# A change to a kernel

A Trainium2 kernel in raw Bass. Each change is traced through the code before it is run; then its result is given, and at the end why.

## The inputs

From the reference program:

~~~python
D_MODEL = 1024
BATCH = 1
SEQ = 512
DEPTH = 1
DEC_BATCH = 1
DEC_SEQ = 64
PAST_LEN = 512
CHUNK = 64
Q_BLOCK = 128
EPS = 1e-6
R_HEADS = 4
R_DK = 128
R_DV = 2 * R_DK
ROPE_BASE = 10000.0
D_HEADS = 4
D_DH = 128
D_DV = 2 * D_DH
R_QK_W = R_HEADS * R_DK
R_V_W = R_HEADS * R_DV
D_QK_W = D_HEADS * 2 * D_DH
D_V_W = D_HEADS * D_DV
SPLITS = (R_QK_W, R_QK_W, R_V_W, R_V_W, D_QK_W, D_QK_W, D_V_W, D_MODEL, D_MODEL)
SPLIT_POINTS = tuple(int(s) for s in np.cumsum(SPLITS)[:-1])
IN_W = int(sum(SPLITS))
N_GROUPS = 4
EXP_PER_GROUP = 4
N_EXPERTS = N_GROUPS * EXP_PER_GROUP
TOP_K = 2
D_FF = 512
kernel_name = "hybrid_retention_diffattn_hmoe_stream_step"
F32 = jnp.float32
_drawn_inputs = setup_inputs
def setup_inputs(seed: int = 0) -> dict:
    key = jax.random.key(seed)
    ks = jax.random.split(key, 32)
    nrm = lambda k, shape, scale: jax.random.normal(k, shape, F32) * scale
    gain = lambda k, shape: 1.0 + 0.02 * jax.random.normal(k, shape, F32)
    L = DEPTH
    return {
        "x_prompt": nrm(ks[0], (BATCH, SEQ, D_MODEL), 1.0),
        "x_sample": nrm(ks[1], (DEC_BATCH, DEC_SEQ, D_MODEL), 1.0),
        "cache_k": nrm(ks[2], (L, DEC_BATCH, PAST_LEN, D_HEADS, 2 * D_DH), 1.0),
        "cache_v": nrm(ks[3], (L, DEC_BATCH, PAST_LEN, D_HEADS, D_DV), 1.0),
        "state_ret": nrm(ks[4], (L, DEC_BATCH, R_HEADS, R_DK, R_DV), 1.0),
        "g_mix": gain(ks[5], (L, D_MODEL)),
        "w_in": nrm(ks[6], (L, D_MODEL, IN_W), D_MODEL ** -0.5),
        "g_q": gain(ks[7], (L, D_DH)),
        "g_k": gain(ks[8], (L, D_DH)),
        "lambda_q1": nrm(ks[9], (L, D_DH), 0.1),
        "lambda_k1": nrm(ks[10], (L, D_DH), 0.1),
        "lambda_q2": nrm(ks[11], (L, D_DH), 0.1),
        "lambda_k2": nrm(ks[12], (L, D_DH), 0.1),
        "g_ret": gain(ks[13], (L, R_DV)),
        "w_ret_o": nrm(ks[14], (L, R_V_W, D_MODEL), R_V_W ** -0.5),
        "g_sub": gain(ks[15], (L, D_DV)),
        "w_diff_o": nrm(ks[16], (L, D_V_W, D_MODEL), D_V_W ** -0.5),
        "w_out": nrm(ks[17], (L, D_MODEL, D_MODEL), D_MODEL ** -0.5),
        "g_ffn": gain(ks[18], (L, D_MODEL)),
        "w_group": nrm(ks[19], (L, D_MODEL, N_GROUPS), D_MODEL ** -0.5),
        "b_group": nrm(ks[20], (L, N_GROUPS), 0.01),
        "w_expert": nrm(ks[21], (L, D_MODEL, N_EXPERTS), D_MODEL ** -0.5),
        "b_expert": nrm(ks[22], (L, N_EXPERTS), 0.01),
        "w_gate": nrm(ks[23], (L, N_EXPERTS, D_MODEL, D_FF), D_MODEL ** -0.5),
        "w_up": nrm(ks[24], (L, N_EXPERTS, D_MODEL, D_FF), D_MODEL ** -0.5),
        "w_down": nrm(ks[25], (L, N_EXPERTS, D_FF, D_MODEL), D_FF ** -0.5),
    }
def setup_inputs(seed=0):
    import zlib
    import numpy as np
    out = dict(_drawn_inputs(seed))
    spreads = {}
    factors = {'g_k': 2.703,
     'g_ret': 2.899,
     'g_sub': 7.526,
     'b_group': 18.273,
     'b_expert': 16.227,
     'g_ffn': 3.097}
    for name, (base, spread) in spreads.items():
        noise = np.random.default_rng([zlib.crc32(name.encode()), seed]).standard_normal(out[name].shape)
        drawn = base * np.exp(spread * noise) if base else spread * noise
        out[name] = __import__('jax').numpy.asarray(drawn.astype(out[name].dtype))
    for name, factor in factors.items():
        out[name] = (out[name] * factor).astype(out[name].dtype)
    return out
~~~

## The kernel

This version passes the check below. Parts that the changes do not touch are left out, as marked.

~~~python
import math
import numpy as np
import concourse.bass as bass
from concourse import mybir
P = 128
D_MODEL = 1024
PROMPT = 512
SAMPLE = 64
PAST = 512
CHUNK = 64
TT = 5
PT = PROMPT // P
# ... lines 13 to 15 left out
H = 4
DK = 128
DV = 256
IN_W = 8192
KC = D_MODEL // P
COLS = 512
NE, NG, EPG = 16, 4, 4
# ... lines 23 to 26 left out
ORDER = (0, PT, 1, 2, 3)
# ... lines 28 to 33 left out
IN_CHUNKS = IN_W // COLS
OUT_CHUNKS = 3 * D_MODEL // COLS
CHUNKS = IN_CHUNKS + OUT_CHUNKS
PURE = 8
BPC = D_MODEL * COLS // P // BLK
# ... lines 39 to 89 left out
def build(nc, a, o):
# ... lines 91 to 108 left out
    fold = after("fold", [SAMPLE, COLS], f32)
# ... lines 110 to 127 left out
    stat = after("stat", [P, 5, TT, H], f32)
# ... lines 129 to 133 left out
    stage = [at(f"stage{i}", [P, TT, COLS], f32, stage_at[i]) for i in range(3)]
# ... lines 135 to 141 left out
    sq_tmp = after("sq_tmp", [P, COLS], f32)
# ... lines 143 to 179 left out
    gate = [at(f"gate{i}", [P, TT, COLS], f32, gate_at[i]) for i in range(5)]
    gffn = at("gffn", [P, D_MODEL], f32, X + 40960)
    md, x2 = od, ro
# ... lines 183 to 222 left out
    y_exp = (y_exp0, y_exp1)
# ... lines 224 to 232 left out
    ps = nc.alloc_psum_tensor("ps", [P, 8, COLS], f32)
    psf = ps[:, :, :].rearrange("p b c -> p (b c)")
    def scratch(name, rows, cols):
        return nc.dram_tensor(name, (rows, cols), f32, kind="Internal").ap()
    z = {"q": scratch("z_q", ROWS, D_MODEL), "rq": scratch("z_rq", ROWS, COLS), "rk": scratch("z_rk", ROWS, COLS),
# ... lines 238 to 275 left out
    p_ready, p_evacuated = sem("p_ready"), sem("p_evacuated")
    wrs_ready, x2_squared, x2_rooted = sem("wrs_ready"), sem("x2_squared"), sem("x2_rooted")
# ... lines 278 to 280 left out
    row_ready, dispatched, meta_ready = sem("row_ready"), sem("dispatched"), sem("meta_ready")
    x_loaded = [sem("x_loaded0"), sem("x_loaded1")]
    slots_ready, onehot_ready = sem("slots_ready"), sem("onehot_ready")
    sample_kept, rows_a_in = sem("sample_kept"), sem("rows_a_in")
    x_tr, xhi_ready, xlo_ready = sem("x_tr"), sem("xhi_ready"), sem("xlo_ready")
    silu_ready, act_ready = sem("silu_ready"), sem("act_ready")
    a_tr, ahi_ready, alo_ready = sem("a_tr"), sem("ahi_ready"), sem("alo_ready")
    y_evac, y_scattered = sem("y_evac"), [sem("y_scattered0"), sem("y_scattered1")]
    y_half_ready, y_half_landed = sem("y_half_ready"), sem("y_half_landed")
    def chunk_block(n):
# ... lines 291 to 293 left out
        else:
            p, j = divmod(c - IN_CHUNKS, 2)
            w, c0 = a[("w_diff_o", "w_ret_o", "w_out")[p]][0], j * COLS
        return w[half * 512:(half + 1) * 512, c0:c0 + COLS].rearrange("(k p) c -> p k c", p=P)
# ... lines 298 to 312 left out
    def hi_of(i, q):
        return hi_slots[HI_ORDER[expert_block(i, q) % SPL]]
# ... lines 315 to 321 left out
    def dense_hi(act, n):
        act.wait_ge(raw_full[dense_raw(n)], 16 * (n // WR + 1 if n < LAST else 1))
        if n >= LAST:
            act.wait_ge(p_evacuated, TT * (3 + n - LAST))
# ... lines 326 to 332 left out
    def split_hi(act, j, i, q):
# ... lines 334 to 341 left out
        nc.scalar.copy(hi_of(i, q), raw_of(i, q)).then_inc(hi_ready, 1)
# ... lines 343 to 354 left out
    def split_lo(dve, j, i, q):
        dve.wait_ge(hi_ready, number(j, i, q) + 1)
        nc.vector.tensor_tensor(lo_of(i, q), raw_of(i, q), hi_of(i, q).bitcast(f32),
# ... lines 358 to 363 left out
    def out_unit(x, t):
        return TT * x + t if x < 4 else 4 * TT + 2 * ORDER.index(t) + x - 4
    def wait_out(eng, x, t):
        if x < 4:
            wait_product(eng, p_ready, IN_CHUNKS, IN_CHUNKS + x, t)
        elif t != ORDER[-1]:
            eng.wait_ge(p_ready, 4 * (TT - 1) + 2 * ORDER.index(t) + x - 3)
        else:
            eng.wait_ge(blocks_used, BPC * (IN_CHUNKS + x + 1))
    def x2_done(t):
        return out_unit(5, t) + 1
    def product(out, s_h, s_l, w_h, w_l, first, last):
        nc.tensor.matmul(out, s_h, w_h, start=first, stop=False)
        nc.tensor.matmul(out, s_l, w_h, start=False, stop=False)
        return nc.tensor.matmul(out, s_h, w_l, start=False, stop=last)
# ... lines 379 to 393 left out
    def value_parts(h, t, cached):
        if cached:
            return vc_tok[:, t, :], vc_hi[:, t, :], vc_lo[:, t, :]
        rows = slice(0, P if t < PT else SAMPLE)
# ... lines 398 to 403 left out
    def scores_view(g):
# ... lines 405 to 407 left out
        return psf[:, 2 * COLS:2 * COLS + 2 * (PAST + SAMPLE)].rearrange("p (m c) -> p m c", m=2)
    def source_unit(s, t):
        return 2 * TT * s + 2 * (ORDER.index(t) if s == 4 else t)
# ... lines 411 to 415 left out
    def _(sp):
        def dense_load(n):
            if n == LAST:
                sp.wait_ge(state_stored, 32 * H)
            elif n > LAST:
                sp.wait_ge(src_ready, 3 * TT)
            elif n >= WR:
                sp.wait_ge(blocks_used, n - WR + 1)
            sp.dma_start(raw_slots[dense_raw(n)].rearrange("p (k c) -> p k c", k=4), chunk_block(n))\
                .then_inc(raw_full[dense_raw(n)], 16)
        def load_x(t):
            sp.dma_start(x_tok[:, t, :], a["x_prompt"][0, t * P:(t + 1) * P, :]).then_inc(x_in[t], 16)
        load_x(0)
        sp.dma_start(gmix[:, :], a["g_mix"][0].partition_broadcast(P)).then_inc(gmix_in, 16)
        dense_load(0)
        sp.dma_start(gen[:, :], a["c_gen"]).then_inc(gen_in, 16)
        load_x(1)
        dense_load(1)
        load_x(2)
        load_x(3)
        sp.dma_start(x_tok[0:SAMPLE, PT, :], a["x_sample"][0]).then_inc(x_in[PT], 16)
        for n in range(2, N0):
            dense_load(n)
            g = n - FILL_AT
            if 0 <= g < NG:
                e = EPG * g
                sp.dma_start(x_slots[e * CAP:(e + EPG) * CAP, :].rearrange("(e c) x -> c e x", e=EPG)[0:P, :, :],
                             a["c_empty"][g % 2].unsqueeze(1).to_broadcast([P, EPG, XW])).then_inc(slots_empty, 16)
            elif g == NG:
                both = a["c_empty"].rearrange("s p x -> (s p) x")
                sp.dma_start(x_slots[PAD:PAD + 2 * P, :], both).then_inc(slots_empty, 16)
                sp.dma_start(y_dram[SINK:SINK + 2 * P, :], both[:, 0:D_MODEL]).then_inc(y_init, 16)
        def expert_load(j, i, q, e, kind, part):
            m = expert_block(i, q)
            if j is None and m < RAW:
                if m < 2:
                    sp.wait_ge(blocks_used, LAST - 2)
                elif m < WR + 2:
                    sp.wait_ge(blocks_used, LAST - 1 + m - 2)
                elif m == 6:
                    sp.wait_ge(p_evacuated, TT * OUT_CHUNKS - 1)
                elif m == 7:
                    sp.wait_ge(p_evacuated, TT * OUT_CHUNKS)
# ... lines 459 to 466 stand in the diff
            if kind == "w_down":
                src = w[e, part * 256:(part + 1) * 256, :].rearrange("(p k) c -> p k c", p=P)
                dst = raw_of(i, q).rearrange("p (k c) -> p k c", k=2)
            else:
                src = w[e, part * 512:(part + 1) * 512, :].rearrange("(p k) c -> p k c", p=P)
                dst = raw_of(i, q).rearrange("p (k c) -> p k c", k=4)
            sp.dma_start(dst, src).then_inc(full_of(i, q), 16)
        def keep_x2(t):
            sp.wait_ge(p_evacuated, x2_done(t))
            sp.dma_start(y_dram[t * P:(t + 1) * P, :], x2[:, t, :]).then_inc(sample_kept if t == PT else y_init, 16)
        def expert_pass(j):
            for i in range(NE):
                for q, (kind, part) in enumerate((("w_up", 0), ("w_up", 1), ("w_gate", 0), ("w_gate", 1))):
                    if j is None and i == 0 and q == 2:
                        for t in ORDER[:PT]:
                            keep_x2(t)
                    expert_load(j, i, q if i else 2 + q, i, kind, part)
                if j is None and i == 0:
                    keep_x2(ORDER[PT])
                for part in range(2 if i else 0):
                    expert_load(j, i, 4 + part, i - 1, "w_down", part)
            for part in range(2):
                expert_load(j, NE, part, NE - 1, "w_down", part)
        expert_pass(None)
        sp.wait_ge(npass_ready, 1)
        passes = sp.value_load(npass[0:1, 0:1], min_val=1, max_val=TT)
        with sp.If(passes > 1):
            with sp.Fori(1, passes) as j:
                expert_pass(j)
    @block.gpsimd
    def _(pool):
        own = Steps(pool, pool_step)
        dma = pool.dma_start
        pool.wait_ge(x_in[PT], 16)
        dma(rot[:, :, :, :], a["c_rot"].rearrange("p (a t c) -> p a t c", a=4, t=TT)).then_inc(rot_in, 16)
        dma(gq[:, :], a["g_q"][0].partition_broadcast(P)).then_inc(rot_in, 16)
# ... lines 503 to 530 left out
        def load_gate(kind, half, i):
            c0 = half * COLS
            if kind == "x":
                dma(gate[i][:, 0:PT, :], tiles(a["x_prompt"][0], c0, c0 + COLS, 0, PT)).then_inc(gate_in[i], 16)
                dma(gate[i][0:SAMPLE, PT, :], a["x_sample"][0][:, c0:c0 + COLS]).then_inc(gate_in[i], 16)
            else:
                dma(gate[i][:, :, :], tiles(z[kind], c0, c0 + COLS)).then_inc(gate_in[i], 16)
        for c, (kind, _, c0) in enumerate(SECTION[0:PURE]):
# ... lines 539 to 544 left out
            if c in DVE_CHUNKS:
                pool.wait_ge(z_staged, DVE_CHUNKS.index(c) + 1)
            else:
                pool.wait_ge(z_evacuated, TT * (c + 1))
            if kind in "kv":
                dma(tiles(z[kind], c0, c0 + COLS, 0, PT), stage[c % 3][:, 0:PT, :]).then_inc(stage_stored[c % 3], 16)
                dma(z[kind][PROMPT:REAL, c0:c0 + COLS], stage[c % 3][0:SAMPLE, PT, :])\
                    .then_inc(stage_stored[c % 3], 16)
            else:
                dma(tiles(z[kind], c0, c0 + COLS), stage[c % 3][:, :, :]).then_inc(stage_stored[c % 3], 16)
# ... lines 555 to 560 left out
        for u in range(TT * PURE, TT * IN_CHUNKS):
# ... lines 562 to 618 left out
            dma(z[kind][t * P:(t + 1) * P, c0:c0 + COLS], ring[:, t, :]).then_inc(ring_stored[t], 16)
# ... lines 620 to 638 left out
        pool.wait_ge(p_evacuated, TT)
        load_gate("x", 0, 0)
        pool.wait_ge(p_evacuated, 2 * TT)
        load_gate("x", 1, 1)
        pool.wait_ge(slots_empty, 16 * (NG + 1))
        for n, t in enumerate(ORDER):
            rows = P if t < PT else SAMPLE
            if n == TT - 2:
                pool.wait_ge(dispatched, 16 * 2 * n)
# ... lines 648 to 652 left out
            for k in range(2):
                pool.indirect_dma_start(out=x_slots,
                                        out_offset=bass.IndirectOffsetOnAxis(ap=dest[0:rows, t, k:k + 1], axis=0),
                                        in_=rows_out[0:rows, t, :], in_offset=None).then_inc(dispatched, 16)
        pool.wait_ge(dispatched, 16 * 2 * TT)
        def load_rows(j, i):
            if j == 0:
                dma(x_exp[i % 2][:, :], x_slots[CAP * EXPERT[i]:CAP * EXPERT[i] + P, :]).then_inc(x_loaded[i % 2], 16)
            else:
                pool.indirect_dma_start(out=x_exp[i % 2][:, :], out_offset=None, in_=x_slots,
                                        in_offset=bass.IndirectOffsetOnAxis(ap=slot_at[:, EXPERT[i]:EXPERT[i] + 1], axis=0))\
                    .then_inc(x_loaded[i % 2], 16)
        def scatter(i, e):
            pool.wait_ge(y_evac, 2 * (e + 1))
            if e >= 2:
                pool.wait_ge(y_scattered[i % 2], 16 * (e // 2))
            pool.indirect_dma_start(out=y_dram, out_offset=bass.IndirectOffsetOnAxis(ap=s_idx[:, i:i + 1], axis=0),
                                    in_=y_exp[i % 2][:, :], in_offset=None, compute_op=ALU.add)\
                .then_inc(y_scattered[i % 2], 16)
        def scatter_half(c, e, landed):
            pool.wait_ge(y_evac, 2 * e + c + 1)
            pool.wait_ge(y_scattered[(NE - 1) % 2], 16 * (e // 2))
            pool.indirect_dma_start(out=y_dram.rearrange("r (c x) -> (r c) x", c=2),
                                    out_offset=bass.IndirectOffsetOnAxis(ap=s_half[:, c:c + 1], axis=0),
                                    in_=y_exp[(NE - 1) % 2][:, c * COLS:(c + 1) * COLS], in_offset=None,
                                    compute_op=ALU.add).then_inc(landed, 16)
        def expert_pass(j):
# ... lines 680 to 682 left out
            if j == 0:
                pool.wait_ge(x_tr, 2)
# ... lines 685 to 691 left out
            for i in range(NE):
                if i + 2 < NE:
                    pool.wait_ge(x_tr, 2 * (e0 + i + 1))
# ... lines 695 to 715 left out
    def _(act):
        own = Steps(act, act_step)
        roots = [0]
        def root():
            roots[0] += 1
            act.wait_ge(ms_ready, roots[0])
            nc.scalar.activation(stat[:, 2, :, :], stat[:, 1, :, :], ACT.Sqrt).then_inc(rms_ready, 1)
        def lower_half(bank):
            nc.scalar.copy(fold[:, :], ps[SAMPLE:P, bank, :]).then_inc(fold_ready, 1)
        def source_hi(s, t):
            rows = P if t < PT else SAMPLE
            for half in range(2):
                u = source_unit(s, t) + half
                act.wait_ge(src_transposed, u + 1)
                nc.scalar.copy(s_hi[:, 4 * half:4 * half + 4, t * P:t * P + rows],
                               ps[:, source_bank(u), :].rearrange("p (k c) -> p k c", k=4)[:, :, 0:rows])\
                    .then_inc(shi_ready, 1)
        def square_x(t):
# ... lines 734 to 736 left out
            nc.scalar.activation(sq_x[:, :], x_tok[:, t, :], ACT.Square,
                                 accum_out=stat[:, 0, t, 0:1]).then_inc(x_squared, 1)
        dense_hi(act, 0)
        source_hi(0, 0)
# ... lines 741 to 743 left out
        source_hi(0, 1)
# ... lines 745 to 747 left out
        source_hi(0, 2)
        square_x(4)
        source_hi(0, 3)
        root()
        source_hi(0, 4)
        act.wait_ge(x_squared, TT)
        act.wait_ge(x_scaled, 1)
        def evacuate_z(c, t):
            u = TT * c + t
            kind = SECTION[c][0]
            func = {"rg": ACT.Silu, "gr": ACT.Sigmoid}.get(kind, ACT.Copy)
# ... lines 759 to 789 left out
            hb, key = h % 2, ("head", h, k)
            bank = small_bank(key)
            if k < 6:
                m, part = divmod(k, 3)
                evacuate(key, [((kT[hb][:, m, 0:PROMPT], kT[hb][:, m, PROMPT:PROMPT + PAST],
                                 qT[hb][:, m, 0:PROMPT])[part], bank)])
            else:
                evacuate(key, [(kT[hb][:, :, PROMPT + PAST:KEYS],
                                bank[:, 0:2 * SAMPLE].rearrange("p (m c) -> p m c", m=2)),
                               (qT[hb][:, :, PROMPT:ROWS], bank[:, P:3 * P].rearrange("p (m c) -> p m c", m=2))])
        def mixed_part(u):
            n = min(u % TT + 1, PT)
            key = ("mix", u, 0)
            evacuate(key, [(aT_hi[:, 0:n, :], small_bank(key)[:, 0:n * P].rearrange("p (k c) -> p k c", k=n))])
            if u % TT == PT:
                key = ("mix", u, 1)
                evacuate(key, [(aT_hi[0:SAMPLE, PT, :], small_bank(key)[0:SAMPLE, 0:P])])
        def ret_prompt(h):
            if h:
                act.wait_ge(qint_ready, h)
            evacuate(("ret", h, 0), [(rqT[:, 0:PROMPT], small_bank(("ret", h, 0)))])
            evacuate(("ret", h, 1), [(rkT[:, 0:PROMPT], small_bank(("ret", h, 1)))])
        def ret_sample(h):
            bank = small_bank(("ret", h, 2))
            evacuate(("ret", h, 2), [(rqT[:, PROMPT:ROWS], bank[:, 0:P]), (rkT[:, PROMPT:ROWS], bank[:, P:2 * P])])
        def square_o(u):
            h, t = divmod(u, TT)
            act.wait_ge(o_copied, u + 1)
            if u:
                act.wait_ge(o_squared, u)
            nc.scalar.activation(sq_att[:, :], od[:, t, h * DV:(h + 1) * DV], ACT.Square,
                                 accum_out=stat[:, 0, t, h:h + 1]).then_inc(o_squared, 1)
        def square_ro(u):
            h, t = divmod(u, TT)
            act.wait_ge(ro_copied, u + 1)
            if u:
# ... lines 826 to 836 stand in the diff
            rows = slice(0, P if t < PT else SAMPLE)
            act.wait_ge(top_ready, ORDER.index(t) + 1)
            nc.scalar.activation(g_exp[rows, :], lt[rows, 0:NG], ACT.Exp, bias=neg_top[rows, 0:1],
                                 accum_out=g_sum[rows, 0:1])
            nc.scalar.activation(ratio[rows, 0:1], top[rows, 2:3], ACT.Exp, bias=neg_top[rows, 1:2])\
                .then_inc(exps_ready, 1)
        def open_gate(half):
            act.wait_ge(gate_in[half], 16)
            nc.scalar.activation(gate[half][:, :, :], gate[half][:, :, :], ACT.Sigmoid).then_inc(gate_opened, 1)
        for c in range(PURE):
            kind = SECTION[c][0]
            for t in range(TT):
                if c == PURE - 1 and t == 1:
                    act.wait_ge(lam_dots, 1)
                    nc.scalar.activation(lam[:, 2:4], lam[:, 0:2], ACT.Exp).then_inc(lam_exps, 1)
                if c == PURE - 2 and t >= 2:
                    for k in ((0, 1, 2), (3, 4), (5, 6))[t - 2]:
                        if k == 0:
                            act.wait_ge(x_squared, TT)
                        head_part(0, k)
                    if t == 2:
                        dense_hi(act, 2 * c + 2)
                evacuate_z(c, t)
                if t == 2 or t == 1 and c != PURE - 2:
                    dense_hi(act, 2 * c + 1 + t)
            if kind in ("k", "q"):
                root()
        def values_hi(h, t):
            act.wait_ge(v_in[h % 2], 32 * (h // 2 + 1))
            if h and t == 0:
                act.wait_ge(av_ready, TT * h - 1)
            for k, cached in V_TILES[t]:
                if k == PT and h:
                    act.wait_ge(av_ready, TT * h)
                if cached:
                    act.wait_ge(vc_in, 16 * (h + 1))
                src, hi, _ = value_parts(h, k, cached)
                nc.scalar.copy(hi, src).then_inc(vhi_ready, 1)
        for g in range(UNITS):
# ... lines 876 to 883 left out
            for m in range(2):
                nc.scalar.activation(prob[:, m, 0:width], scores_view(g)[:, m, :], ACT.Exp,
                                     bias=neg_max[:, g, m:m + 1], scale=SC,
                                     accum_out=sums[:, g, m:m + 1]).then_inc(exp_ready, 1)
# ... lines 888 to 900 left out
        for r in range(UNITS):
# ... lines 902 to 910 left out
            if r == 2:
                root()
            if r == UNITS - 1:
                open_gate(0)
            evacuate_z(c, t)
            if r < 2:
                square_o(UNITS - 2 + r)
            if r >= 1:
                square_ro(r - 1)
            if r >= 16:
                source_hi(1, r - 16)
        square_ro(UNITS - 1)
        source_hi(1, PT)
        root()
        def lower_half_of(x):
            wait_out(act, x, PT)
            if x == 0:
                act.wait_ge(z_evacuated, TT * IN_CHUNKS)
            else:
                act.wait_ge(p_evacuated, TT * x if x < 5 else out_unit(4, PT) + 1)
            lower_half(out_unit(x, PT) % 2)
        for x in range(4):
            c = IN_CHUNKS + x
            for t in range(TT):
                if t in (1, 2):
                    dense_hi(act, 2 * c + 1 + t)
                if x == 0 and t == 3:
                    open_gate(1)
                if x == 3 and t == 3:
                    dense_hi(act, LAST)
                if x % 2 == 1 and t >= 1:
                    source_hi(2 + x // 2, t - 1)
                if x == 2 and t == 0:
                    source_hi(2, PT)
            lower_half_of(x)
        dense_hi(act, LAST + 1)
# ... lines 947 to 954 stand in the diff
            if n in (2, 3):
                split_hi(act, 0, 0, n)
# ... lines 957 to 962 stand in the diff
        split_hi(act, 0, 0, 5)
        def x_parts(i, e):
            for half in range(2):
                act.wait_ge(x_tr, 2 * e + half + 1)
                if isinstance(e, int) and e == 1 and half == 1:
                    act.wait_ge(blocks_used, number(0, 0, 6))
                nc.scalar.copy(x_hi[:, 4 * half:4 * half + 4, :],
                               ps[:, rows_bank(e, half), :].rearrange("p (k c) -> p k c", k=4)).then_inc(xhi_ready, 1)
        def gate_silu(j, i, e):
            act.wait_ge(blocks_used, number(j, i, 4 if not isinstance(i, int) or i > 0 else 6))
            nc.scalar.activation(silu[:, :], ps[:, gate_bank(e), :], ACT.Silu).then_inc(silu_ready, 1)
        def act_hi(i, e):
            act.wait_ge(a_tr, e + 1)
            nc.scalar.copy(a_parts(i)[0], ps[:, 4, :].rearrange("p (k c) -> p k c", k=FK)).then_inc(ahi_ready, 1)
        def weigh(j, i, step, q_end):
            e = NE * j + i
            if i == NE - 1:
                act.wait_ge(y_half_ready, j + 1)
            else:
                act.wait_ge(blocks_used, number(j, step, q_end))
            act.wait_ge(meta_ready, e + 1)
            if not isinstance(e, int) or e >= 2:
                act.wait_ge(y_scattered[i % 2], 16 * (NE // 2 * j + i // 2))
# ... lines 986 to 992 stand in the diff
            act_hi(i - 1, e - 1)
            for q in (6, 7) if last else (6, 7, 8):
                split_hi(act, j, i, q)
            gate_silu(j, i, e)
            if not last:
                x_parts(i + 1, e + 1)
                for q in (9, 10, 11):
                    split_hi(act, j, i, q)
            if last:
                act_hi(i, e)
            weigh(j, i - 1, i, 6)
        def expert_pass(j):
            if isinstance(j, int):
                x_parts(0, NE * j)
                for q in (6, 7, 8, 9):
                    split_hi(act, j, 0, q)
                x_parts(1, NE * j + 1)
                gate_silu(j, 0, NE * j)
                for q in (10, 11):
                    split_hi(act, j, 0, q)
            else:
                for q in range(2, 8):
                    split_hi(act, j, 0, q)
                x_parts(0, NE * j)
                for q in (8, 9, 10):
                    split_hi(act, j, 0, q)
                gate_silu(j, 0, NE * j)
                x_parts(1, NE * j + 1)
                split_hi(act, j, 0, 11)
            for i in range(1, NE - 1):
                step(j, i)
            step(j, NE - 1, last=True)
            weigh(j, NE - 1, NE, 2)
        expert_pass(0)
        act.wait_ge(npass_ready, 1)
        passes = act.value_load(npass[0:1, 0:1], min_val=1, max_val=TT)
# ... lines 1029 to 1032 left out
    def _(dve):
        own = Steps(dve, dve_step)
        v = nc.vector
        roots = [0]
        def ask_root(src, count):
            roots[0] += 1
            v.tensor_scalar(stat[:, 1, :, :], src, 1.0 / count, EPS, ALU.mult, ALU.add).then_inc(ms_ready, 1)
        def take_root():
            dve.wait_ge(rms_ready, roots[0])
            own(v.reciprocal(stat[:, 3, :, :], stat[:, 2, :, :]))
        def source_lo(s, t):
            for half in range(2):
                u = source_unit(s, t) + half
                dve.wait_ge(shi_ready, u + 1)
                ks, rows = slice(4 * half, 4 * half + 4), P if t < PT else SAMPLE
# ... lines 1048 to 1056 left out
        own(v.memset(stat[:, :, :, :], 1.0))
# ... lines 1058 to 1079 left out
        ask_root(stat[:, 0, :, :], D_MODEL)
        dve.wait_ge(rms_ready, roots[0])
        v.reciprocal(x_rstd[:, :], stat[:, 2, :, 0]).then_inc(x_scaled, 1)
# ... lines 1083 to 1089 left out
        def normed_heads(c):
# ... lines 1091 to 1093 left out
            rstd = stat[:, 3, :, :].rearrange("p t (h o) -> p (t h) o", o=1).to_broadcast([P, TT * H, DK])
# ... lines 1095 to 1104 left out
        for c, (kind, _, _) in enumerate(SECTION[0:PURE]):
            zc = stage[c % 3][:, :, :]
            if c in DVE_CHUNKS[1:]:
                dve.wait_ge(z_staged, DVE_CHUNKS.index(c))
            if c == PURE - 1:
                lambdas()
            for t in range(TT):
                if t == PT:
                    sum_dense(c)
                if kind in ("k", "q"):
                    dve.wait_ge(z_evacuated, TT * c + t + 1)
                    own(v.tensor_tensor(sq_tmp[:, :], zc[:, t, :], zc[:, t, :], ALU.mult))
                    own(v.tensor_reduce(stat[:, 0, t, :], sq_tmp[:, :].rearrange("p (h c) -> p h c", h=4),
                                        AX.X, ALU.add))
                if kind in ("rq", "rk"):
# ... lines 1120 to 1131 left out
                    last = v.tensor_tensor(x_b, rot_tmp[:, 2], rot_tmp[:, 3], ALU.add)
# ... lines 1133 to 1138 left out
            if kind in ("k", "q"):
                ask_root(stat[:, 0, :, :], DK)
# ... lines 1141 to 1189 left out
        def head_norm(dst, t, gain):
            for h in range(H):
                part = dst[:, t, h * DV:(h + 1) * DV]
                ins = v.scalar_tensor_tensor(part, part, stat[:, 3, t, h:h + 1], gain[:, :], ALU.mult, ALU.mult)
# ... lines 1194 to 1219 left out
        for r in range(UNITS):
# ... lines 1221 to 1238 left out
            if r == 2:
                dve.wait_ge(o_squared, UNITS)
                ask_root(stat[:, 0, :, :], DV)
            if r == 3:
                take_root()
                own(v.tensor_scalar(stat[:, 3, :, :], stat[:, 3, :, :], 1.0 - LAM_INIT, None, ALU.mult))
# ... lines 1245 to 1259 left out
        ask_root(stat[:, 4, :, :], DV)
        def gated_ro(t):
            for ins in head_norm(ro, t, gret):
                own(ins)
            for k in range(2):
                dve.wait_ge(gate_in[2 + k], 16)
                part = ro[:, t, k * COLS:(k + 1) * COLS]
# ... lines 1267 to 1286 left out
        def evacuate_out(x, t):
# ... lines 1288 to 1294 left out
            rows, cols = slice(0, P if t < PT else SAMPLE), slice(k * COLS, (k + 1) * COLS)
            g_t, out = gate_x[rows, t, :], md[rows, t, cols]
            product_t = ps[rows, out_unit(x, t) % 2, :] if t < PT else fold[:, :]
            if p == 0:
                v.tensor_tensor(out, product_t, g_t, ALU.mult).then_inc(p_evacuated, 1)
            elif p == 1:
                own(v.tensor_tensor(g_t, product_t, g_t, ALU.mult))
                v.tensor_tensor(out, out, g_t, ALU.add).then_inc(p_evacuated, 1)
            else:
                v.tensor_tensor(x2[rows, t, cols], product_t, g_t, ALU.add).then_inc(p_evacuated, 1)
# ... lines 1305 to 1322 left out
        def rows_of_tile(t):
            rows = slice(0, P if t < PT else SAMPLE)
            v.scalar_tensor_tensor(rows_out[rows, t, 0:D_MODEL], x2[rows, t, :], x2_rms[rows, 1, t:t + 1],
                                   gffn[rows, :], ALU.mult, ALU.mult)
        def root_of_tile(t):
            rows = slice(0, P if t < PT else SAMPLE)
            dve.wait_ge(x2_rooted, ORDER.index(t) + 1)
            own(v.reciprocal(x2_rms[rows, 1, t:t + 1], x2_rms[rows, 0, t:t + 1]))
        def choose(t):
            rows = slice(0, P if t < PT else SAMPLE)
            rstd, got = x2_rms[rows, 1, t:t + 1], ps[:, 2, t * 2 * NR:(t + 1) * 2 * NR]
            dve.wait_ge(logits_ready, ORDER.index(t) + 1)
# ... lines 1335 to 1360 left out
        def place_rows(t):
            rows = slice(0, P if t < PT else SAMPLE)
            w_out = rows_out[rows, t, D_MODEL + 1:D_MODEL + 1 + NE]
            dve.wait_ge(pos_ready, ORDER.index(t) + 1)
            own(v.tensor_tensor(place[rows, :], ps[rows, 7, t * NE:(t + 1) * NE], base16[rows, :], ALU.add))
            n = ORDER.index(t) - (TT - 2)
# ... lines 1367 to 1374 left out
            dve.wait_ge(exps_ready, ORDER.index(t) + 1)
# ... lines 1376 to 1429 left out
        def x_parts(i, e):
            for half in range(2):
# ... lines 1432 to 1434 left out
                part = slice(4 * half, 4 * half + 4)
# ... lines 1436 to 1445 left out
        def step(j, i, last=False):
# ... lines 1447 to 1456 left out
        before = [own.n]
        def expert_pass(j):
# ... lines 1459 to 1462 left out
            if isinstance(j, int):
# ... lines 1464 to 1468 left out
                dve.wait_ge(x_loaded[0], 16)
# ... lines 1470 to 1485 left out
        before[0] = own.n
# ... lines 1487 to 1491 left out
    def _(pe):
# ... lines 1493 to 1505 left out
        def dense(s, c, t, ready, within=None):
# ... lines 1507 to 1510 left out
            if u >= 2:
                if u < TT * IN_CHUNKS + 2:
                    pe.wait_ge(z_evacuated, u - 1)
                else:
                    pe.wait_ge(p_evacuated, u - TT * IN_CHUNKS - 1)
            bank, rows = ps[:, u % 2, :], slice(t * P, (t + 1) * P)
            for k in range(KC):
                half, kk = divmod(k, 4)
                n, cols = BPC * c + half, slice(kk * COLS, (kk + 1) * COLS)
                w_h, w_l = hi_slots[dense_hi_at(n)][:, cols], lo_slots[dense_raw(n)][:, cols]
                if t == 0 and kk == 0:
                    pe.wait_ge(lo_ready, n + 1)
                if t < PT:
                    last = product(bank, s_hi[:, k, rows], s_lo[:, k, rows], w_h, w_l, k == 0, k == KC - 1)
# ... lines 1525 to 1533 left out
        def transposes(key, parts):
            if small_n[key] >= 2:
                pe.wait_ge(tr_evacuated, small_n[key] - 1)
                ahead = small[small_n[key] - 2]
                if ahead in mixes:
                    pe.wait_ge(mix_low, mixes.index(ahead) + 1)
# ... lines 1540 to 1546 left out
        def head_part(h, k):
            if k == 0:
                pe.wait_ge(kq_in, 64 * (h + 1))
            if k < 6:
                m, part = divmod(k, 3)
                cols = slice(m * DK, (m + 1) * DK)
                transposes(("head", h, k), four(lambda t: (k_tok, kc_tok, q_tok)[part][:, t, cols]))
# ... lines 1554 to 1564 left out
        def scores(g):
# ... lines 1566 to 1570 left out
            base = 2 * COLS
            for m in range(2):
# ... lines 1573 to 1576 left out
                else:
                    first, width = base + m * (PAST + SAMPLE), PAST + SAMPLE
                    cut = COLS - first % COLS
                    mm(psf[:, first:first + cut], q, kT[hb][:, m, PROMPT:PROMPT + cut], start=True, stop=True)
                    last = mm(psf[:, first + cut:first + width], q, kT[hb][:, m, PROMPT + cut:KEYS],
# ... lines 1582 to 1590 left out
        def weighted_values(u):
# ... lines 1592 to 1595 left out
            pe.wait_ge(mix_low, mixes.index(("mix", u, mix_uses(u) - 1)) + 1)
            out = ps[:, 7, 0:DV]
            if ut < PT:
                for k in range(ut + 1):
                    _, v_h, v_l = value_parts(uh, k, 0)
                    last = product(out, aT_hi[:, k, :], aT_lo[:, k, :], v_h, v_l, k == 0, k == ut)
            else:
                for k in range(PT):
                    _, v_h, v_l = value_parts(uh, k, 1)
                    product(out, aT_hi[:, k, :], aT_lo[:, k, :], v_h, v_l, k == 0, False)
                _, v_h, v_l = value_parts(uh, PT, 0)
                last = product(out, aT_hi[0:SAMPLE, PT, :], aT_lo[0:SAMPLE, PT, :], v_h, v_l, False, True)
# ... lines 1608 to 1666 left out
        def tile_state(r):
# ... lines 1668 to 1671 left out
            rows, cols = (P, slice(0, DV)) if t < PT else (SAMPLE, slice(DV, 2 * DV))
            mm(ps[:, 4, cols], kw[0:rows, t, :], rv_tok[0:rows, h % 2, t, :], start=True, stop=True)\
# ... lines 1674 to 1680 left out
                transposed_mix(UNITS - 1)
            ret_scores(r)
            if t == PT and h + 1 < H:
                ret_part(h + 1)
            dense(0, PURE + H + h, t, z_ready)
            if r == 0:
                weighted_values(UNITS - 1)
            ret_out(r)
            tile_state(r)
            if r >= 16:
                attended_source(r - 16)
        attended_source(PT)
        def next_source(x, t):
            if x == 1:
                pe.wait_ge(src_ready, 2 * TT + t + 1)
                source(2, t, ro[:, t, :])
            elif x == 3:
                pe.wait_ge(p_evacuated, TT * x + t + 1)
                source(3, t, md[:, t, :])
            else:
                pe.wait_ge(p_evacuated, x2_done(t))
                source(4, t, x2[:, t, :])
        def logits(t):
            rows, out = slice(t * P, (t + 1) * P), ps[:, 2, t * 2 * NR:(t + 1) * 2 * NR]
            pe.wait_ge(slo_ready, source_unit(4, t) + 2)
            for k in range(KC):
                last = mm(out, s_hi[:, k, rows], w_rs[:, k, :], start=k == 0, stop=t == PT and k == KC - 1)
                if t < PT:
                    last = mm(out, s_lo[:, k, rows], w_rs[:, k, :], start=False, stop=k == KC - 1)
            last.then_inc(logits_ready, 1)
        def positions(n):
            pe.wait_ge(sel_ready, n + 1)
            if n:
                pe.wait_ge(row_ready, n)
            out = ps[:, 7, ORDER[n] * NE:(ORDER[n] + 1) * NE]
            for s in range(n + 1):
# ... lines 1717 to 1725 stand in the diff
        for x in range(4):
            for t in range(TT):
                dense(1 + x // 2, IN_CHUNKS + x, t, p_ready)
                if x % 2 == 1 and t >= 1:
                    next_source(x, t - 1)
                if x == 2 and t == 0:
                    next_source(1, PT)
# ... lines 1733 to 1739 stand in the diff
            return slice(4 * half * P + k, 4 * (half + 1) * P, 4)
        def placed_rows(n, half):
            t = ORDER[TT - 2 + n]
            pe.wait_ge(onehot_ready, n + 1)
            for k in range(4):
                last = mm(ps[:, half, k * P:(k + 1) * P], rows_out[:, t, rows_of(half, k)], onehot[:, n, :],
                          start=n == 0 and k == 0, stop=n == 1 and k == 3)
            return last
        def slot_rows(half):
            pe.wait_ge(rows_a_in, 16)
            for k in range(4):
                mm(ps[:, half, k * P:(k + 1) * P], rows_a[:, rows_of(half, k)], ident, start=False, stop=False)
        positions(PT - 1)
        next_source(5, ORDER[PT])
        logits(ORDER[PT])
        for half in range(2):
            placed_rows(0, half)
        positions(PT)
        for half in range(2):
            slot_rows(half)
            placed_rows(1, half).then_inc(x_tr, 1)
        pe.wait_ge(row_ready, TT)
        for s in range(TT):
            last = mm(ps[:, 7, TT * NE:(TT + 1) * NE], ones16[:, :], sel[:, s, :], start=s == 0, stop=s == TT - 1)
        last.then_inc(pos_ready, 1)
        def rows_in(j, i):
            e = NE * j + i
            pe.wait_ge(x_loaded[i % 2], 16 * (NE // 2 * j + i // 2 + 1))
            pe.wait_ge(xlo_ready, 2 * e)
            for half in range(2):
                for k in range(4):
                    rows_of = slice(4 * half * P + k, 4 * (half + 1) * P, 4)
                    last = transpose(ps[:, 5 + half, k * P:(k + 1) * P], x_exp[i % 2][:, rows_of], ident)
                last.then_inc(x_tr, 1)
        def up_gate(j, i, e, q0, first=False):
# ... lines 1775 to 1780 stand in the diff
                    pe.wait_ge(xlo_ready, 2 * e + b + 1)
                if first and e == 0 and b == 3:
                    rows_in(j, 1)
                if first and e == 1 and b == 1:
                    acts_in(0)
                pe.wait_ge(lo_ready, number(j, i, q) + 1)
                for kk in range(4):
                    k, cols = 4 * (b % 2) + kk, slice(kk * COLS, (kk + 1) * COLS)
                    last = product(ps[:, (gate_bank if b // 2 else up_bank)(e), :], x_hi[:, k, :], x_lo[:, k, :], hi_of(i, q)[:, cols],
                                   lo_of(i, q)[:, cols], k == 0, k == KC - 1)
                last.then_inc(blocks_used, 1)
        def acts_in(e):
            pe.wait_ge(act_ready, e + 1)
            for k in range(FK):
                rows_of = slice(2 * P * (k // 2) + k % 2, 2 * P * (k // 2 + 1), 2)
                last = transpose(ps[:, 4, k * P:(k + 1) * P], act_t[:, rows_of], ident)
            last.then_inc(a_tr, 1)
        def down(j, i, e, q0, first=False, between=False):
            pe.wait_ge(alo_ready, e + 1)
            if not first:
                pe.wait_ge(y_evac, 2 * e)
            for b in range(2):
                q = q0 + b
                pe.wait_ge(lo_ready, number(j, i, q) + 1)
                for kk in range(2):
                    for c in range(2):
                        k, cols = 2 * b + kk, slice((2 * kk + c) * COLS, (2 * kk + c + 1) * COLS)
                        last = product(ps[:, 2 + c, :], a_hi[:, k, :], a_lo[:, k, :], hi_of(i, q)[:, cols],
                                       lo_of(i, q)[:, cols], k == 0, k == FK - 1)
                last.then_inc(blocks_used, 1)
                if between and b == 0:
# ... lines 1812 to 1824 stand in the diff
            e0 = NE * j
            first = isinstance(j, int)
            if first:
                up_gate(j, 0, e0, 2, first)
            else:
                rows_in(j, 0)
                up_gate(j, 0, e0, 2)
                rows_in(j, 1)
                acts_in(e0)
            up_gate(j, 1, e0 + 1, 0, first)
            rows_in(j, 2)
            down(j, 1, e0, 4, first)
            for i in range(2, NE - 1):
                acts_in(e0 + i - 1)
                up_gate(j, i, e0 + i, 0)
                rows_in(j, i + 1)
                down(j, i, e0 + i - 1, 4)
            acts_in(e0 + NE - 2)
            up_gate(j, NE - 1, e0 + NE - 1, 0)
            down(j, NE - 1, e0 + NE - 2, 4, between=True)
            down_by_halves(j, e0 + NE - 1)
        expert_pass(0)
        pe.wait_ge(npass_ready, 1)
        passes = pe.value_load(npass[0:1, 0:1], min_val=1, max_val=TT)
        with pe.If(passes > 1):
            with pe.Fori(1, passes) as j:
                expert_pass(j)
    block.__exit__(None, None, None)
def stored(c, s):
    return sum(32 if SECTION[k][0] in ("k", "v") else 16 for k in range(min(c + 1, PURE)) if k % 3 == s)
_INS = ["x_prompt", "x_sample", "cache_k", "cache_v", "state_ret", "g_mix", "w_in", "g_q", "g_k", "lambda_q1",
        "lambda_k1", "lambda_q2", "lambda_k2", "g_ret", "w_ret_o", "g_sub", "w_diff_o", "w_out", "g_ffn", "w_group",
        "b_group", "w_expert", "b_expert", "w_gate", "w_up", "w_down"]
_OUTS = {"y": (SINK + 2 * P, D_MODEL), "k_new": (REAL, D_MODEL), "v_new": (REAL, D_MODEL),
         "s_prompt": (H, DK, DV), "s_sample": (H, DK, DV)}
def kernel(**inputs):
# ... lines 1861 to 1876 left out
~~~

## The check

Each version is built for the chip and then run in the instruction-level simulator with its race detector on. The run must end, and the outputs must be finite and agree with the reference within bounds. A version can fail by a data race, a semaphore race, a deadlock, NaN or inf, wrong values, a read of memory that it has not written, or a refusal by the build. The simulator fills memory that was never written with NaN and refuses most reads of bytes that still belong to an earlier tile.

## Change 1, to the kernel above

~~~diff
--- before.py
+++ after.py
@@ -459,8 +459,8 @@
                 elif m == 8:
                     sp.wait_ge(y_init, 16 * TT)
                     sp.wait_ge(sample_kept, 16)
-                    for k in range(2):
-                        sp.wait_ge(x_loaded[k], 16)
+                    sp.wait_ge(x_tr, 2)
+                    sp.wait_ge(dispatched, 16 * 2 * TT)
             else:
                 sp.wait_ge(blocks_used, number(0 if j is None else j, i, q) - RAW + 1)
             w, e = a[kind][0], EXPERT[e]
@@ -826,11 +826,14 @@
                 act.wait_ge(ro_squared, u)
             nc.scalar.activation(sq_ret[:, :], ro[:, t, h * DV:(h + 1) * DV], ACT.Square,
                                  accum_out=stat[:, 4, t, h:h + 1]).then_inc(ro_squared, 1)
+        def square_x2(t):
+            rows = slice(0, P if t < PT else SAMPLE)
+            act.wait_ge(p_evacuated, x2_done(t))
+            nc.scalar.activation(psf[rows, 3 * COLS:5 * COLS], x2[rows, t, :], ACT.Square,
+                                 accum_out=stat[rows, 0, t, 0:1]).then_inc(x2_squared, 1)
         def root_x2(t):
             rows = slice(0, P if t < PT else SAMPLE)
-            act.wait_ge(p_evacuated, x2_done(t))
-            own(nc.scalar.activation(psf[rows, 3 * COLS:5 * COLS], x2[rows, t, :], ACT.Square,
-                                     accum_out=stat[rows, 0, t, 0:1]))
+            act.wait_ge(x2_squared, ORDER.index(t) + 1)
             nc.scalar.activation(x2_rms[rows, 0, t:t + 1], stat[rows, 0, t, 0:1], ACT.Sqrt, scale=1.0 / D_MODEL,
                                  bias=eps[rows, 0:1]).then_inc(x2_rooted, 1)
         def exps(t):
@@ -947,8 +950,9 @@
         source_hi(3, PT)
         for n, t in enumerate(ORDER):
             if n:
+                square_x2(ORDER[n - 1])
+                source_hi(4, ORDER[n - 1])
                 root_x2(ORDER[n - 1])
-                source_hi(4, ORDER[n - 1])
             if t == PT:
                 lower_half_of(4)
                 lower_half_of(5)
@@ -957,6 +961,7 @@
             if n:
                 exps(ORDER[n - 1])
         source_hi(4, ORDER[PT])
+        square_x2(ORDER[PT])
         root_x2(ORDER[PT])
         split_hi(act, 0, 0, 4)
         exps(ORDER[PT])
@@ -986,7 +991,7 @@
             for c in range(2):
                 if i == NE - 1 and c == 1:
                     act.wait_ge(blocks_used, number(j, step, q_end))
-                nc.scalar.activation(y_exp[i % 2][:, c * COLS:(c + 1) * COLS], ps[:, 2 + c, :], ACT.Copy,
+                nc.scalar.activation(y_exp[i % 2][:, c * COLS:(c + 1) * COLS], ps[:, (0 if i == NE - 1 else 2) + c, :], ACT.Copy,
                                      scale=slot_w[:, i:i + 1]).then_inc(y_evac, 1)
         def step(j, i, last=False):
             e = NE * j + i
@@ -1717,9 +1722,7 @@
                 last = mm(out, (tri16 if s == n else ones16)[:, :], sel[:, ORDER[s], :], start=s == 0, stop=s == n)
             last.then_inc(pos_ready, 1)
         def route(n):
-            if n == 0:
-                next_source(3, PT)
-            else:
+            if n:
                 next_source(5, ORDER[n - 1])
             if n >= 2:
                 positions(n - 2)
@@ -1733,7 +1736,9 @@
         pe.wait_ge(wrs_ready, 1)
         for n, t in enumerate(ORDER):
             dense(3, IN_CHUNKS + 4, t, p_ready, within=n)
-            if n:
+            if n == 0:
+                next_source(3, PT)
+            else:
                 logits(ORDER[n - 1])
             dense(3, IN_CHUNKS + 5, t, p_ready)
         def rows_of(half, k):
@@ -1775,6 +1780,8 @@
             if not first:
                 pe.wait_ge(act_ready, e)
                 pe.wait_ge(xlo_ready, 2 * (e + 1))
+            if i == 0 and not first:
+                pe.wait_ge(y_evac, 2 * e)
             for b in range(4):
                 q = q0 + b
                 if first and b < 2:
@@ -1812,13 +1819,12 @@
                     acts_in(e + 1)
         def down_by_halves(j, e):
             pe.wait_ge(alo_ready, e + 1)
-            pe.wait_ge(y_evac, 2 * e)
             pe.wait_ge(lo_ready, number(j, NE, 1) + 1)
             p_hi, p_lo = a_parts(NE - 1)
             for c in range(2):
                 for k in range(FK):
                     q, cols = k // 2, slice((2 * (k % 2) + c) * COLS, (2 * (k % 2) + c + 1) * COLS)
-                    last = product(ps[:, 2 + c, :], p_hi[:, k, :], p_lo[:, k, :], hi_of(NE, q)[:, cols],
+                    last = product(ps[:, c, :], p_hi[:, k, :], p_lo[:, k, :], hi_of(NE, q)[:, cols],
                                    lo_of(NE, q)[:, cols], k == 0, k == FK - 1)
                 last.then_inc(*((y_half_ready, 1) if c == 0 else (blocks_used, 2)))
         def expert_pass(j):
~~~

### Trace

1. Hunks in order.
   - SP, block m == 8: the waits on `x_loaded[0..1]` ≥ 16 become `x_tr` ≥ 2 and `dispatched` ≥ 160.
   - ACT: the Square into `psf[rows, 3*COLS:5*COLS]` (banks 3, 4) moves into `square_x2`, which increments `x2_squared`. `root_x2` waits on that and no longer uses `own`.
   - ACT loop: `source_hi(4, prev)` now stands between square and root. The tail gains `square_x2(ORDER[PT])`.
   - ACT `weigh`: i = 15 reads banks 0, 1 instead of 2, 3.
   - PE `route`: n = 0 no longer calls `next_source(3, PT)`; the call comes after `dense(…+4, ORDER[0])`.
   - PE `up_gate`: a new wait `y_evac` ≥ 2e for i = 0 in later passes.
   - PE `down_by_halves`: the `y_evac` wait is dropped and the outputs go to `ps[:, c, :]`.

2. SP wait. Which accesses did `x_loaded` cover that the new pair might miss? Pool waits `dispatched, 16 * 2 * TT` = 160 before `load_rows`, and printed code shows `pool.wait_ge(x_tr, 2)` at j == 0. The new waits name those two facts directly: all ten indirect DMAs have read `rows_out`, and PE has finished `placed_rows` and `slot_rows` on `rows_out` and `rows_a`. Per tile there are 2 increments of 16, so over 5 tiles the total is exactly 160. This is the full count, which the Trainium skill's "DMA: Bandwidth & Descriptors" requires for landed data. What is lost is the completion of the `x_exp` loads, which write `x_exp` and read DRAM. `x_exp` and the raw slots are both live during the experts. The slot addresses and Pool's lines 685 to 691 are left out, so an overlap there cannot be excluded from print.

3. Can the new SP wait hang? `x_tr` = 2 needs `onehot_ready` 2, `rows_a_in` and `positions(PT)`. The old wait already needed `x_tr` 2 through Pool, so it was at least as strong. No new cycle arises.

4. `x2_squared`. It is already declared in the `wrs_ready, x2_squared, x2_rooted` line. The earlier printed code has no increment of it. Now each tile gives 1: ORDER positions 0..4 give values 1..5, and `root_x2(t)` waits index + 1, so 1 for tile 0, 2 for PT and 5 for tile 3. ACT is the only printed incrementer. Every use of `root_x2` has a preceding `square_x2`: in the loop for n = 1..4, and in the tail for ORDER[4].

5. Same-engine hazards after dropping `own`. The Sqrt reads `stat[rows, 0, t, 0:1]`, the Square's accumulator. The skill's VectorE page says such an unsemaphored read is not safe, and a ScalarE accumulator used as the next op's `scale` is one of its named cases. Here `act.wait_ge(x2_squared, …)` stands before the Sqrt, while the increment hangs on the Square itself. The next tile's Square overwrites banks 3, 4; the preceding root waited for the previous Square, so that write is ordered too. `source_hi` between them writes `s_hi` and does not touch `stat`. Its `source_bank` values are left out, but its order relative to the Square is unchanged.

6. Could delaying the root behind `source_hi` make a cycle? ACT at n waits for PE's transposes of ORDER[n-1], made in `route(n)` inside `dense(…4, ORDER[n])`.
   - PE needs `p_evacuated` ≥ `x2_done(ORDER[n-1])`, which DVE gives before the root can matter; the Square waits for that same value.
   - Earlier on PE stand `logits(ORDER[n-2])`, which waits `slo_ready` of tile n-2, and `positions(n-3)`, which waits `sel_ready` and `row_ready` of older tiles.
   - Both stand before `dense(…5, ORDER[n-1])`. DVE must have passed that work before unit (5, n-1) can even be evacuated, so it cannot sit behind the root of tile n-1.
   - Inside `route(n)`, `positions(n-2)` comes after the transposes, so ACT's release does not depend on it.
   - For n = 1 the preceding source is (3, PT), and `dense(…4, PT)` consumes it before it ends.

   The first, middle and last trips (n = 1, 3, 4) all obey this. The tail already had `source_hi` before the root.

7. Moved `next_source(3, PT)`. It waits `p_evacuated` ≥ 5·3+4+1 = 20, then transposes `md` PT. Its consumer is `dense(3, …, PT)` at n = 1, because ORDER = (0, 4, 1, 2, 3). The new place is after unit 20 and before unit 21, which is still before that consumer. Is someone waiting on it in order to let unit 20 run? Unit 20 waits `p_evacuated` ≥ 19 and `lo_ready` for blocks 40, 41. ACT splits their high parts at x = 3, t = 1, 2, before `source_hi(3, PT)`, while `dense_hi(LAST + 1)` needs 20 evacuations, also before it. DVE's order of the low parts is left out; it would have to be unusual, with blocks 40, 41 after `source_lo(3, PT)`, to close a ring. The source numbering is kept, since (3, PT) still precedes (4, 0).

8. Banks 0, 1 in `down_by_halves`. `up_bank` and `gate_bank` are left out. Banks 2, 3 serve down, 4 the activations and 5, 6 the rows, so 0, 1 are natural for up and gate. Suppose they hold expert 15's up and gate. PE waits `alo_ready` ≥ e + 1 = 16. The low parts of expert 15 need `a_tr` 16, which `acts_in(15)` gives after `act_ready` ≥ 16, the increment on the product made from silu and up. The gate bank was read by the silu before that product. So both old contents are consumed. Banks 0, 1 also hold expert 0's transposed rows, but `up_gate` for later experts waits for `xlo_ready` counts past their 2.

9. Dropped `y_evac` ≥ 30. It kept PE off banks 2, 3 until `weigh(14)` had read them. PE no longer writes there, so ACT may read 2, 3 while PE writes 0, 1: different banks, clean under the PSUM page's collision rule. `weigh(15)` c = 0 waits `y_half_ready` ≥ j + 1, incremented by bank 0's last matmul; c = 1 waits `blocks_used` ≥ number(j, NE, 2), incremented by 2 after bank 1. Reader and writer use the same index c. Each bank's chain opens with `k == 0`, so its bits are cleared, and bank 1's start leaves bank 0 alone. `weigh(14)` needs a smaller `blocks_used` value; later growth does not harm it.

10. Next pass. Up or gate of its expert 0 could overwrite banks 0, 1 before `weigh(15)` reads them. The new `pe.wait_ge(y_evac, 2 * e)` with e = 16j waits for 32 at j = 1, exactly two per expert for 16 experts. PE has already issued the increments that ACT needs from it to reach 32, and the `meta_ready` and `y_scattered` counts that `weigh` also waits for belong to the pass just ended, so there is no hang. `rows_in(j, 0)` runs ahead of it but writes only 5, 6. Banks 2, 3 are protected by `down`'s own `y_evac` ≥ 2·e0. In the first pass e = 0 and nothing is pending. The runtime form `2 * e` is already used in `down`.

11. Legality: ACT reads fp32 PSUM and writes `y_exp`, 512 columns in one bank, so the shapes are unchanged. Both sides, `weigh` and `down_by_halves`, moved together.

12. Weighing. No printed line leaves a hazard open. The riskiest new access is the last expert's write into banks 0, 1, closed by `pe.wait_ge(alo_ready, e + 1)` within the pass and by the new `y_evac` wait across passes. What remains is the unseen slot overlay behind SP's m == 8 and the unseen DVE order. The forecast is a pass.

Verdict before the run: it passes the check (chance of passing: 86 in 100).

### Result

The version passed the check. It also gave the right result on a Trainium2 chip.

## Why change 1 passed

A near version failed with a data race:

~~~text
RaceCondition: Single-core race (core 0)
WRITE(raw_x7_152) without proper synchronization with prior op READ(rows_out_124) which is PE instruction #3280, but this WRITE is only synchronized with PE instructions through #3275. The current op is SDMA packets on HWDGE queue of SP (qSPDynamicHW) engines 0,1,2,3,4,5,6,7,8,9,10,11,12,13,14,15 (#73 on engine 0).
Prior Instruction I-11102 :  PE Matmult wait:S[onehot_ready]>=2 out=[dt.float32@ps_set:[[4096, 128], [1, 128]]] in=[dt.float32@onehot_178_set+128:[[256, 128], [1, 128]], dt.float32@rows_out_124_set+3168:[[5280, 128], [4, 128]]] start_tensor_calc=False stop_tensor_calc=False tile_size=(128, 128) tile_position=(0, 0) 
[cut]
~~~

From that version to this one (the hunks that bear on the fault; 9 others are left out):

~~~diff
--- before.py
+++ after.py
@@ -460,4 +460,5 @@
                     sp.wait_ge(y_init, 16 * TT)
                     sp.wait_ge(sample_kept, 16)
+                    sp.wait_ge(x_tr, 2)
                     sp.wait_ge(dispatched, 16 * 2 * TT)
             else:
~~~

The easiest break is at `elif m == 8`. The change drops the waits on `x_loaded`, which had covered PE's reads of `rows_out`: Pool runs `pool.wait_ge(x_tr, 2)` at j == 0, ahead (likely, as the lines between are cut) of the first row loads.

The new `sp.wait_ge(x_tr, 2)` states that order directly. `placed_rows(1, half).then_inc(x_tr, 1)` hangs on the last matmul of each half, so 2 means that both halves have read `rows_out`. The Trainium skill's TensorE page says matmuls complete in program order, so the earlier reads are finished too.

The near version had only `dispatched` at 160. That covers the ten indirect DMAs that read `rows_out`, not PE. Its message names a WRITE of `raw_x7_152` by SP's queue against PE #3280, with SP ordered only through #3275. The operand `rows_out_124_set+3168` with `onehot_178_set+128` and `onehot_ready>=2` is `placed_rows(1, 0)` at k = 0: tile 3, since 3 × 1056 = 3168. The write is the m == 11 load, which stands behind the waits at m == 8.

The deciding rule comes from the code and the message: a DMA that reuses bytes must wait for every engine's reads of them, and `dispatched` counts one reader only. The move of the last expert's output to banks 0 and 1 holds by `alo_ready` within a pass and by the new `y_evac` wait between passes; no message tests removing those.

The trace in hindsight. The forecast was right. Step 2 decided it: 2 × 16 × 5 = 160 covers the indirect DMAs, and `x_tr` at 2 covers PE's reads of `rows_out`. Steps 9 and 10 support the bank move: 2 × 15 = 30 for the dropped wait, 2 × 16 = 32 for the new one. 

Step 8 guessed that banks 0 and 1 hold up and gate. Steps 2 and 7 left open the slot overlay and DVE's order. The near message shows that a raw slot shares bytes with `rows_out`. The passing run found no race from dropping the `x_loaded` waits and no hang from the moved `next_source(3, PT)`.

To carry over. When a wait on a later event is replaced by waits on earlier ones before a DMA reuses a buffer, list every engine that reads or writes the old bytes and check that each is covered by a wait, directly or through what the signaller had itself waited for; here `dispatched` covers the DMA readers and `x_tr` the PE readers, where the old `x_loaded` waits had covered both through Pool.
